# A change to a kernel

A Trainium2 kernel in raw Bass. Each change is traced through the code before it is run; then its result is given, and at the end why.

## The inputs

From the reference program:

~~~python
D_MODEL = 1024
BATCH = 1
SEQ = 2048
DEPTH = 1
CTX_LEN = 256
GRID_W = 64
SSD_HEADS = 8
SSD_HEAD_DIM = 64
SSD_WIDTH = SSD_HEADS * SSD_HEAD_DIM
SSD_GROUPS = 2
SSD_STATE = 64
SSD_CONV = 5
SSD_CHUNK = 128
SSD_XBC = SSD_WIDTH + 2 * SSD_GROUPS * SSD_STATE
DT_MIN = 0.001
DT_MAX = 0.1
GLA_HEADS = 4
GLA_KEY_DIM = 64
GLA_VAL_DIM = 128
GLA_QK = GLA_HEADS * GLA_KEY_DIM
GLA_WIDTH = GLA_HEADS * GLA_VAL_DIM
GLA_GATE_RANK = 16
GLA_GATE_NORM = 16.0
GLA_CHUNK = 64
MIX_WIDTH = SSD_WIDTH + GLA_WIDTH
IN_DIM = SSD_WIDTH + SSD_XBC + SSD_HEADS + 2 * GLA_QK + 2 * GLA_WIDTH + GLA_GATE_RANK
N_EXPERTS = 32
N_EXPERT_GROUPS = 8
EXPERTS_PER_GROUP = N_EXPERTS // N_EXPERT_GROUPS
TOP_K = 2
EXPERT_FF = 512
MOE_BLOCK = 128
NORM_EPS = 1e-6
kernel_name = 'hybrid_ssd_gla_moe_prefix_dit'
~~~

The reference program's inputs, by name, type and shape:

~~~text
x: float32 [1, 2048, 1024]
c: float32 [1, 1024]
ctx: float32 [1, 256, 1024]
c_ctx: float32 [1024]
w_mod: float32 [1, 1024, 6144]
b_mod: float32 [1, 6144]
norm1_g: float32 [1, 1024]
norm2_g: float32 [1, 1024]
w_in: float32 [1, 1024, 2840]
conv_w: float32 [1, 5, 768]
conv_b: float32 [1, 768]
dt_bias_f: float32 [1, 8]
dt_bias_b: float32 [1, 8]
a_log_f: float32 [1, 8]
a_log_b: float32 [1, 8]
d_skip: float32 [1, 8]
ssd_norm_g: float32 [1, 512]
gk_up_f: float32 [1, 16, 256]
gk_bias_f: float32 [1, 256]
gk_up_b: float32 [1, 16, 256]
gk_bias_b: float32 [1, 256]
gla_norm_g: float32 [1, 128]
w_out: float32 [1, 1024, 1024]
w_router: float32 [1024, 32]
router_bias: float32 [32]
w_gate: float32 [1, 32, 1024, 512]
w_up: float32 [1, 32, 1024, 512]
w_down: float32 [1, 32, 512, 1024]
final_norm_g: float32 [1024]
~~~

## The kernel

This version passes the check below. Parts that the changes do not touch are left out, as marked.

~~~python
from contextlib import ExitStack
import concourse.bass as bass
from concourse import mybir
ALU = mybir.AluOpType
ACT = mybir.ActivationFunctionType
F32 = mybir.dt.float32
I32 = mybir.dt.int32
AX = mybir.AxisListType.X
P = 128
D = 1024
KT = D // P
SEQ = 2048
# ... lines 13 to 17 left out
LT = SEQ // P
# ... lines 19 to 71 left out
def build(nc, A, out, debug=()):
# ... lines 73 to 84 left out
    with ExitStack() as top:
# ... lines 86 to 95 left out
        route = {
            "logits": keep("logits", [P, LT, NE]), "gate": keep("gate", [P, LT, 2]),
# ... lines 98 to 247 left out
def projection(nc, A, C, w, w_loaded, cond, sel, tok_rec, feat_rec):
# ... lines 249 to 255 left out
    with ExitStack() as ctx:
# ... lines 257 to 277 left out
        rstd = sb("rstd", [P, 2])
# ... lines 279 to 401 left out
        def _(pool):
# ... lines 403 to 405 left out
            def head(it, use, buf, is_ctx):
# ... lines 407 to 412 left out
                pool.tensor_tensor(rstd[:, :], ss[:, :, 0], ss[:, :, 1], ALU.add).then_inc(rstd_done, 1)
                hold(pool, rstd_done, it * 3 + 1, pool_held)
                pool.tensor_scalar(rstd[:, :], rstd[:, :], 1.0 / D, EPS, ALU.mult, ALU.add).then_inc(rstd_done, 1)
                pool.wait_ge(rstd_done, it * 3 + 2)
                pool.tensor_tensor(rstd[:, :], rstd[:, :], mhalf[:, :], ALU.pow).then_inc(rstd_done, 1)
# ... lines 418 to 519 left out
        def _(dve):
# ... lines 521 to 525 left out
            def head(it, use, buf, is_ctx):
                dve.wait_ge(rstd_done, it * 3 + 3)
                for s in range(2):
                    i = dve.tensor_scalar(xg[:, s, :], xg[:, s, :], rstd[:, s:s + 1], None, ALU.mult)
# ... lines 530 to 610 left out
def chunks(nc, A, C, w_hi, w_lo, tok_rec, feat_rec, back_state, fwd_chunk, qk_rec, a_rows):
# ... lines 612 to 614 left out
    with ExitStack() as ctx:
# ... lines 616 to 750 left out
        def _(pe):
# ... lines 752 to 778 left out
            def products(i):
# ... lines 780 to 784 left out
                for d, ssd, first, second, sc, done in ((1, b02[:, 0:256], b02[:, 256:512], b1[:, 0:256], b1[:, 256:256 + P], back_ps),
# ... lines 786 to 799 left out
                    mm.then_inc(done, 1)
# ... lines 801 to 903 left out
def mixer(nc, A, C, w_hi, w_lo, route, tok_rec, feat_rec, back_state, fwd_chunk, qk_rec, a_rows, x_mid, h_rows):
# ... lines 905 to 908 left out
    with ExitStack() as ctx:
# ... lines 910 to 933 left out
        ssm, ssx = sb("ssm", [P, 8]), sb("ssx", [P, 1])
        rs, rsx = sb("rs", [P, 8]), sb("rsx", [P, 1])
        py, po, at, tr = ps("py"), ps("po"), ps("at"), ps("tr")
# ... lines 937 to 945 left out
        lag_done, seg_done, seg_exp, m_ready = (sem(n) for n in ("lag_done", "segments", "segment_exp", "decayed_scores"))
# ... lines 947 to 949 left out
        o_sq, o_rs, o_normed, o_done = (sem(n) for n in ("o_square", "o_rstd", "o_normed", "o_gated"))
        mt_ps, hi_done, lo_done, op_ps = (sem(n) for n in ("m_transposed", "m_hi_done", "m_lo_done", "out_product"))
        x_added, x_sq, x_rs, xs_done, rows_added = (
            sem(n) for n in ("x_added", "x_square", "x_rstd", "x_scaled", "rows_added"))
        xt_ps, xt_done, log_ps, log_done = (sem(n) for n in ("x_transposed", "xT_done", "logits_product", "logits_done"))
# ... lines 955 to 958 left out
        def _(sp):
            for t in range(CT):
                sp.dma_start(fch[t][:, 0:FC_A], fwd_chunk[t][:, 0:FC_A]).then_inc(ctx_loaded, 16)
            sp.dma_start(skip[:, :], A["d_skip"].to_broadcast([P, SH])).then_inc(setup, 16)
            sp.dma_start(w_rt[:, :, :], A["w_router"].rearrange("(k p) e -> p k e", p=P)).then_inc(setup, 16)
            def load_abc(t):
                sp.dma_start(abc[:, :, :, :].rearrange("p d h i -> p (d h i)"),
                             a_rows[t + CT:t + CT + 1].rearrange("a d h i -> a (d h i)").to_broadcast([P, 2 * SH * P])).then_inc(abc_loaded, 16)
            def load_cs(t):
                for g in range(2):
                    for d in range(2):
                        sp.dma_start(cs[64 * g:64 * g + 64, d, :, :].rearrange("p h i -> p (h i)"),
                                     a_rows[t + CT, d:d + 1, 4 * g:4 * g + 4, :].rearrange("a h i -> a (h i)").to_broadcast([64, 4 * P])).then_inc(cs_loaded, 16)
            def load(t):
                b = t % 2
                if t < 2:
                    sp.wait_ge(next_done, t + 1)
                sp.dma_start(fch[b][:, :], fwd_chunk[t + CT]).then_inc(rec_loaded[b], 16)
                sp.dma_start(qks[b][:, :, :, :].rearrange("p a b c -> p (a b c)"), qk_rec[t + CT]).then_inc(rec_loaded[b], 16)
                sp.dma_start(cT[b][:, :], feat_rec[t + CT][:, P:2 * P]).then_inc(rec_loaded[b], 16)
                sp.dma_start(rec[b][:, :], tok_rec[t + CT][:, T_X:T_GF]).then_inc(rec_loaded[b], 16)
                sp.dma_start(bst[b][:, :, :].rearrange("p a b -> p (a b)"), back_state[t + CT]).then_inc(rec_loaded[b], 16)
            def load_zg(t):
                sp.dma_start(zg[t % 2][:, :, :].rearrange("p a b -> p (a b)"), tok_rec[t + CT][:, T_Z:T_LEN]).then_inc(zg_loaded[t % 2], 16)
            def load_x(t):
                sp.dma_start(x1[t % 2][:, :], x_t[t]).then_inc(x_loaded[t % 2], 16)
            load_abc(0)
            load_cs(0)
            load(0)
            load_zg(0)
            for t in range(2):
                load_x(t)
            for n in range(LT + 1):
                now, before, _ = tiles(n)
                if now is not None and now + 1 < LT:
                    sp.wait_ge(lag_done, 4 * now + 4)
                    load_abc(now + 1)
                    if before is not None:
                        sp.wait_ge(o_ps, before + 1)
                        sp.wait_ge(next_done, before + CT + 1)
                    load(now + 1)
                    if before is not None:
                        sp.wait_ge(o_done, before + 1)
                    load_zg(now + 1)
                    sp.wait_ge(y_ps, now + 1)
                    load_cs(now + 1)
                if before is not None:
                    sp.wait_ge(x_added, 2 * before + 2)
                    sp.dma_start(x_mid_t[before], x1[before % 2][:, :]).then_inc(x1_stored[before % 2], 16)
                if before is not None and before + 2 < LT:
                    sp.wait_ge(xs_done, before + 1)
                    sp.wait_ge(x_sq, before + 1)
                    sp.wait_ge(x1_stored[before % 2], 16 * (before // 2 + 1))
                    load_x(before + 2)
            for b in range(2):
                sp.wait_ge(x1_stored[b], 16 * (LT // 2))
        @block.gpsimd
        def _(pool):
            pool.memset(mhalf[:, :], -0.5).then_inc(eps_done, 1)
            pool.wait_ge(eps_done, 1)
            pool.wait_ge(spread_done, 4)
            pool.wait_ge(setup, 32)
            def spread(out, x, by):
                return pool.tensor_tensor(out.rearrange("p (h c) -> p h c", h=SH), x.rearrange("p (h c) -> p h c", h=SH),
                                          by.unsqueeze(2).to_broadcast([P, SH, SP_]), ALU.mult)
            def weighted(t):
                r = rec[t % 2]
                pool.wait_ge(rec_loaded[t % 2], 80 * (t // 2 + 1))
                if t:
                    pool.wait_ge(y_ps, t)
                    pool.wait_ge(y_sum, t)
                for d in range(2):
                    spread(xd[:, d, :], r[:, 0:SW], r[:, M_DT + SH * d:M_DT + SH * (d + 1)]).then_inc(xd_done, 1)
                spread(xD[:, :], r[:, 0:SW], skip[:, :]).then_inc(xd_done, 1)
            eps = [0]
            def rstd(to, of, w, square, done, n):
                pool.wait_ge(square, n)
                pool.tensor_scalar(to, of, EPS, None, ALU.add).then_inc(eps_added, 1)
                eps[0] += 1
                pool.wait_ge(eps_added, eps[0])
                pool.tensor_tensor(to, to, mhalf[:, 0:w], ALU.pow).then_inc(done, 1)
# ... lines 1040 to 1054 stand in the diff
                    if before:
                        pool.wait_ge(xs_done, before)
                    rstd(rsx[:, :], ssx[:, :], 1, x_sq, x_rs, before + 1)
                    pool.wait_ge(xs_done, before + 1)
                    pool.wait_ge(rows_filled, 16 * min(before + 2, LT))
                    pool.dma_start(h_t[before], xs[:, :], accum_op=ALU.add).then_inc(rows_added, 16)
            pool.wait_ge(rows_added, 16 * LT)
        @block.scalar
        def _(act):
            def split_m(t, n):
                act.wait_ge(mt_ps, 2 * t + n + 1)
                act.activation(m_hi[:, 4 * n:4 * n + 4, :], tr[:, n, :].rearrange("p (a b) -> p a b", a=4), ACT.Copy).then_inc(hi_done, 1)
            def decays(t, g):
                act.wait_ge(seg_done, 2 * t + g + 1)
                act.activation(E[:, 4 * g:4 * g + 4, :], E[:, 4 * g:4 * g + 4, :], ACT.Exp).then_inc(seg_exp, 1)
            def inter_decays(t):
                act.wait_ge(cs_loaded, 64 * t + 64)
                act.activation(cs[:, :, :, :], cs[:, :, :, :], ACT.Exp).then_inc(cs_exp, 1)
            def turned_x(t):
                if t:
                    act.wait_ge(log_ps, t)
                for n in range(2):
                    act.wait_ge(xt_ps, 2 * t + n + 1)
                    act.activation(xsT[:, 4 * n:4 * n + 4, :], at[:, n, :].rearrange("p (a b) -> p a b", a=4), ACT.Copy).then_inc(xt_done, 1)
            def squares_y(t):
                act.wait_ge(y_gated, t + 1)
# ... lines 1081 to 1086 stand in the diff
                act.activation(m[:, 0:SW], m[:, 0:SW], ACT.Copy, scale=rs[:, 4:5]).then_inc(y_done, 1)
            def squares_x(t):
                act.wait_ge(x_added, 2 * t + 2)
# ... lines 1090 to 1102 stand in the diff
                                   accum_out=ssm[:, h:h + 1]).then_inc(o_sq, 1)
            decays(0, 0)
            decays(0, 1)
            inter_decays(0)
# ... lines 1107 to 1120 stand in the diff
                        inter_decays(now + 1)
                if before is not None:
                    squares_x(before)
        @block.tensor
        def _(pe):
            for n, part in enumerate((4, 3)):
                if n:
                    pe.wait_ge(spread_done, 2 * n)
                for j in range(KT):
                    mm = pe.matmul(tr[:, j // 4, P * (j % 4):P * (j % 4 + 1)], mod[:, part * KT + j, 0:1].to_broadcast([P, P]), ident[:, :],
                                   start=True, stop=True)
                mm.then_inc(spread_ps, 1)
            pe.wait_ge(setup, 32)
            for k in range(KT):
                mm = pe.matmul(po[:, 0, 0:NE], mod[:, 3 * KT + k, 0:1].to_broadcast([P, P]), w_rt[:, k, :], start=(k == 0), stop=(k == KT - 1))
            mm.then_inc(shift_ps, 1)
            pe.wait_ge(spread_done, 4)
            pe.wait_ge(shift_done, 1)
            def turned_m(t, n):
                pe.wait_ge(o_done if n else y_done, t + 1)
                if t:
                    pe.wait_ge(x_added, 2 * (t - 1) + n + 1)
                for j in range(4):
                    mm = pe.transpose(tr[:, n, P * j:P * (j + 1)], m[:, P * (4 * n + j):P * (4 * n + j + 1)], ident[:, :])
                mm.then_inc(mt_ps, 1)
            def turned_x(t):
                pe.wait_ge(xs_done, t + 1)
                pe.wait_ge(am_done, min(2 * (t + 2) + 2, 2 * LT))
                for n in range(2):
                    for j in range(4):
                        mm = pe.transpose(at[:, n, P * j:P * (j + 1)], xs[:, P * (4 * n + j):P * (4 * n + j + 1)], ident[:, :])
                    mm.then_inc(xt_ps, 1)
            def project(t, ks):
                if ks[0] == 0:
                    pe.wait_ge(hi_done, 2 * t + 2)
                    pe.wait_ge(lo_done, 2 * t + 2)
                for k in ks:
                    for i, (a, w) in enumerate(((m_hi, w_hi), (m_hi, w_lo), (m_lo, w_hi))):
                        for n in range(2):
                            mm = pe.matmul(tr[:, n, :], a[:, k, :], w[:, k, 512 * n:512 * (n + 1)], start=(k == 0 and i == 0),
                                           stop=(k == KT - 1 and i == 2))
                            if k == KT - 1 and i == 2:
# ... lines 1163 to 1169 stand in the diff
            def ssd(t):
                h_f, h_b = st[t % 2], bst[t % 2]
                pe.wait_ge(m_ready, 4 * t + 4)
                pe.wait_ge(xd_done, 3 * t + 2)
                if t:
                    pe.wait_ge(y_sum, t)
                for h in range(SH):
                    for d in range(2):
                        pe.matmul(py[:, h // 4, 64 * (h % 4):64 * (h % 4) + 64], M[:, d, h, :], xd[:, d, 64 * h:64 * h + 64],
                                  start=(d == 0 and h % 4 == 0), stop=False, skip_group_check=True)
                pe.wait_ge(cs_done, t + 1)
                pe.wait_ge(next_done, t + CT)
                for d, h_in in enumerate((h_f, h_b)):
                    for hh in range(4):
                        for g in range(2):
                            h = 4 * g + hh
                            mm = pe.matmul(py[:, h // 4, 64 * (h % 4):64 * (h % 4) + 64], cs[64 * g:64 * g + 64, d, hh, :],
                                           h_in[64 * g:64 * g + 64, 0, 64 * hh:64 * hh + 64], start=False, stop=(d == 1),
                                           skip_group_check=True)
                mm.then_inc(y_ps, 1)
            def attn(t):
                qd, ki = qks[t % 2][:, 0, :, :], qks[t % 2][:, 1, :, :]
                pe.wait_ge(rec_loaded[t % 2], 80 * (t // 2 + 1))
                if t:
                    pe.wait_ge(am_done, 2 * t)
                if t >= 3:
                    pe.wait_ge(xt_done, 2 * (t - 3) + 2)
                for dp in range(4):
                    for hh in range(2):
                        mm = pe.matmul(at[:, hh, P * dp:P * (dp + 1)], ki[64 * hh:64 * hh + 64, dp, :], qd[64 * hh:64 * hh + 64, dp, :],
                                       start=True, stop=True)
                mm.then_inc(at_ps, 1)
            def gla(t):
                r, qd = rec[t % 2], qks[t % 2][:, 0, :, :]
                pe.wait_ge(am_done, 2 * t + 2)
                pe.wait_ge(mid_done, t + CT + 1)
# ... lines 1206 to 1213 stand in the diff
                        for d in range(2):
                            pe.matmul(po[:, hh, P * pair:P * (pair + 1)], am[:, hh, 2 * d + pair, :], r[:, M_V + GV * h:M_V + GV * (h + 1)],
                                      start=(d == 0), stop=False, skip_group_check=True)
                    for d, s_in in enumerate((st[t % 2], bst[t % 2])):
                        for c in range(2):
                            for hh in range(2):
                                mm = pe.matmul(po[64 * c:64 * c + 64, hh, P * pair:P * (pair + 1)],
                                               qd[64 * hh:64 * hh + 64, 2 * d + pair, 64 * c:64 * c + 64],
                                               s_in[64 * hh:64 * hh + 64, 1 + c, P * pair:P * (pair + 1)],
                                               start=False, stop=(d == 1), skip_group_check=True)
# ... lines 1224 to 1246 stand in the diff
            for n, spread in enumerate((scale_bc, shift_bc)):
                dve.wait_ge(spread_ps, n + 1)
                for h in range(2):
                    dve.tensor_copy(spread[:, 512 * h:512 * h + 512], tr[:, h, :]).then_inc(spread_done, 1)
            dve.wait_ge(shift_ps, 1)
            dve.tensor_copy(rt_shift[:, :], po[:, 0, 0:NE]).then_inc(shift_done, 1)
            for b in range(2):
                dve.memset(st[b][:, :, :], 0.0).then_inc(zeroed, 1)
            dve.wait_ge(zeroed, 2)
            dve.wait_ge(spread_done, 4)
            dve.wait_ge(shift_done, 1)
            def state_mid(i, t):
                f, now = fch[i % 2], st[i % 2]
                if i:
                    dve.wait_ge(next_done, i)
                for pair in range(2):
                    c = slice(P * pair, P * (pair + 1))
                    op = dve.scalar_tensor_tensor(out=now[:, 2, c], in0=now[:, 1, c], scalar=f[:, FC_DEC + 4 + 2 * pair:FC_DEC + 5 + 2 * pair],
                                                  in1=f[:, 256 + P * pair:256 + P * (pair + 1)], op0=ALU.mult, op1=ALU.add)
                op.then_inc(mid_done, 1)
            def state_next(i, t):
                f, now, nxt = fch[i % 2], st[i % 2], st[(i + 1) % 2]
                if t is not None and t:
                    dve.wait_ge(o_ps, t)
                dve.tensor_tensor(nxt[:, 0, :].rearrange("p (h c) -> p h c", h=4), now[:, 0, :].rearrange("p (h c) -> p h c", h=4),
                                  f[:, FC_DEC:FC_DEC + 4].unsqueeze(2).to_broadcast([P, 4, SP_]), ALU.mult).then_inc(decayed, 1)
                dve.wait_ge(mid_done, i + 1)
                for pair in range(2):
                    c = slice(P * pair, P * (pair + 1))
                    dve.scalar_tensor_tensor(out=nxt[:, 1, c], in0=now[:, 2, c], scalar=f[:, FC_DEC + 5 + 2 * pair:FC_DEC + 6 + 2 * pair],
                                             in1=f[:, 512 + P * pair:512 + P * (pair + 1)], op0=ALU.mult, op1=ALU.add)
                dve.wait_ge(decayed, i + 1)
                dve.tensor_tensor(nxt[:, 0, :], nxt[:, 0, :], f[:, 0:256], ALU.add).then_inc(next_done, 1)
            dve.wait_ge(ctx_loaded, 16 * CT)
            for i in range(CT):
                state_mid(i, None)
                state_next(i, None)
            def segment(t, g):
                f = fch[t % 2]
                hs = slice(4 * g, 4 * g + 4)
                if g == 0:
                    dve.wait_ge(abc_loaded, 16 * t + 16)
                    dve.wait_ge(rec_loaded[t % 2], 80 * (t // 2 + 1))
                if t:
                    dve.wait_ge(m_ready, 4 * t)
                def lag(out, d):
                    a = f[:, FC_A + SH * d + 4 * g:FC_A + SH * d + 4 * g + 4].unsqueeze(2).to_broadcast([P, 4, P])
                    dve.tensor_tensor(out, abc[:, d, hs, :], a, ALU.subtract).then_inc(lag_done, 1)
                lag(E[:, hs, :], 0)
                if t or g:
                    dve.wait_ge(seg_done, 2 * t + g)
                lag(other[:, :, :], 1)
                dve.wait_ge(lag_done, 4 * t + 2 * g + 2)
                dve.tensor_tensor(E[:, hs, :], E[:, hs, :], other[:, :, :], ALU.min).then_inc(seg_done, 1)
            def decayed_scores(t):
                scm = qks[t % 2][:, 2, :, :].rearrange("p (d g) i -> p d g i", d=2)
                if t:
                    dve.wait_ge(y_ps, t)
                for g in range(2):
                    dve.wait_ge(seg_exp, 2 * t + g + 1)
                    for d in range(2):
                        dve.tensor_tensor(M[:, d, 4 * g:4 * g + 4, :], E[:, 4 * g:4 * g + 4, :],
                                          scm[:, d, g, :].unsqueeze(1).to_broadcast([P, 4, P]), ALU.mult).then_inc(m_ready, 1)
            def decayed_c(t):
                dve.wait_ge(cs_exp, t + 1)
                v = cs[:, :, :, :].rearrange("p d h i -> p (d h) i")
                dve.tensor_tensor(v, cT[t % 2][:, :].unsqueeze(1).to_broadcast([P, 8, P]), v, ALU.mult).then_inc(cs_done, 1)
            def split_m(t, n):
                dve.wait_ge(hi_done, 2 * t + n + 1)
                dve.tensor_tensor(m_lo[:, 4 * n:4 * n + 4, :], tr[:, n, :].rearrange("p (a b) -> p a b", a=4),
                                  m_hi[:, 4 * n:4 * n + 4, :].bitcast(F32), ALU.subtract).then_inc(lo_done, 1)
            def logits(t):
                dve.wait_ge(log_ps, t + 1)
                dve.tensor_tensor(route["logits"][:, t, :], po[:, 0, 256:256 + NE], rt_shift[:, :], ALU.add).then_inc(log_done, 1)
            def masked_attn(t):
                if t:
                    dve.wait_ge(o_ps, t)
                for hh in range(2):
                    dve.wait_ge(at_ps, t + 1)
                    mask = incl_bd[:, :, :].unsqueeze(2).to_broadcast([P, 2, 2, P])
                    dve.tensor_tensor(am[:, hh, :, :].rearrange("p (d a) b -> p d a b", d=2),
                                      at[:, hh, :].rearrange("p (d a b) -> p d a b", d=2, a=2), mask, ALU.mult).then_inc(am_done, 1)
            def gated_y(t):
                dve.wait_ge(y_ps, t + 1)
                dve.wait_ge(xd_done, 3 * t + 3)
                if t:
                    dve.wait_ge(mt_ps, 2 * (t - 1) + 1)
                dve.tensor_tensor(m[:, 0:SW].rearrange("p (g c) -> p g c", g=2), py[:, :, 0:256], xD[:, :].rearrange("p (g c) -> p g c", g=2), ALU.add).then_inc(y_sum, 1)
                dve.wait_ge(y_sum, t + 1)
                dve.wait_ge(zg_loaded[t % 2], 16 * (t // 2 + 1))
                dve.tensor_tensor(m[:, 0:SW], m[:, 0:SW], zg[t % 2][:, 0, :], ALU.mult).then_inc(y_gated, 1)
            def residual(t):
                dve.wait_ge(x_loaded[t % 2], 16 * (t // 2 + 1))
                for n in range(2):
                    dve.wait_ge(op_ps, 2 * t + n + 1)
                    dve.tensor_tensor(x1[t % 2][:, 512 * n:512 * n + 512], tr[:, n, :], x1[t % 2][:, 512 * n:512 * n + 512],
                                      ALU.add).then_inc(x_added, 1)
            def scaled_x(t):
                if t:
                    dve.wait_ge(xt_ps, 2 * t)
                    dve.wait_ge(rows_added, 16 * t)
                dve.wait_ge(x_rs, t + 1)
                dve.scalar_tensor_tensor(out=xs[:, :], in0=x1[t % 2][:, :], scalar=rsx[:, :], in1=scale_bc[:, :],
                                         op0=ALU.mult, op1=ALU.mult).then_inc(xs_done, 1)
            def gated_o(t):
                if t:
                    dve.wait_ge(mt_ps, 2 * (t - 1) + 2)
                dve.wait_ge(o_rs, t + 1)
                dve.tensor_tensor(m[:, SW:D].rearrange("p (a b c) -> p b a c", a=2, b=2), po[:, :, 0:256].rearrange("p b (a c) -> p b a c", a=2),
# ... lines 1356 to 1388 stand in the diff
def load_part(sp, A, weights, w_loaded, n, e, place):
    sp.dma_start(weights[n][:, place, :].rearrange("p a (k f) -> p (a k) f", k=FF // P if n == 2 else KT),
                 A[("w_gate", "w_up", "w_down")[n]][0][e].rearrange("(k p) f -> p k f", p=P)).then_inc(w_loaded[n], 16)
def slots(nc, A, C, route, slot_tok, weights, w_loaded, x_mid, h_rows):
    logits, plan = route["logits"], route["plan"]
    with ExitStack() as ctx:
        sem = Names(nc, ctx, "slt")
        def sb(name, shape, dt=F32):
            return ctx.enter_context(nc.sbuf_tensor(f"{name}_r", shape, dt))
        def ps(name, shape):
            return ctx.enter_context(nc.psum_tensor(f"{name}_r", shape, F32))
        s, sel, selm, eq = (sb(n, [P, LT, NE]) for n in ("sig", "sel", "selm", "eq"))
        hot = [sb(f"hot{j}", [P, LT, NE]) for j in range(2)]
        both, base = sb("both", [P, LT, NE]), sb("base", [P, LT, NE])
        bias = sb("bias", [P, NE])
        hi, lo = sb("hi", [P, LT * NG, 2]), sb("lo", [P, LT * NG, 2])
        gscore, geq, goff = (sb(n, [P, LT, NG]) for n in ("gscore", "geq", "goff"))
        t1, t2 = sb("t1", [P, LT * NG]), sb("t2", [P, LT * NG])
        down_g, down_e = sb("down_g", [P, NG]), sb("down_e", [P, NE])
        best = sb("best", [P, LT])
        wsum = sb("wsum", [P, LT])
        prior = sb("prior", [P, LT + 1, NE])
        limits = sb("limits", [P, 16])
        over = sb("over", [P, NE, 16])
        nblk, bend, bstart = sb("nblk", [P, NE]), sb("bend", [P, NE]), sb("bstart", [P, NE])
        diag, ncol, lec = sb("diag", [NE, NE]), sb("ncol", [NE, 1]), sb("lec", [NE, NE])
        past = sb("past", [1, TAB, NE])
        blk, eb = (sb(n, [1, TAB]) for n in ("blk", "eb"))
        due, more = sb("due", [1, TAB]), sb("more", [1, TAB])
        last = sb("last", [1, 1])
        bnum = sb("bnum", [1, TAB])
        npf = sb("npf", [1, MAXB // 2])
        slot_f = sb("slot_f", [P, LT, 2])
        zero_i = sb("zero_i", [P, TAB * 16], I32)
        slot_rec = sb("slot_rec", [P, LT, 2, 16], I32)
        spare = sb("spare", [P, D])
        excl, tot, pb = ps("excl", [P, LT, NE]), ps("tot", [P, LT, NE]), ps("pb", [P, 512])
        bias_loaded, made, sig_done, both_done, ranks_ps, lec_done, bend_ps, slot_done, cleared, scattered, chain = (
            sem(n) for n in ("bias_loaded", "made", "sigmoid_done", "both_done", "ranks_product", "lec_done", "bend_product",
                             "slots_done", "table_cleared", "scattered", "chain"))
        plan_done, spare_written = sem("plan_done"), sem("spare_written")
        block = ctx.enter_context(nc.Block())
        @block.sync
        def _(sp):
            sp.dma_start(bias[:, :], A["router_bias"].rearrange("(a e) -> a e", a=1).to_broadcast([P, NE])).then_inc(bias_loaded, 16)
            for n in range(3):
                load_part(sp, A, weights, w_loaded, n, 0, slice(0, 1))
            for n in range(3):
                sp.wait_ge(w_loaded[n], 16)
                load_part(sp, A, weights, w_loaded, n, 1, slice(1, 2))
        @block.scalar
        def _(act):
            act.activation(s[:, :, :], logits[:, :, :], ACT.Sigmoid).then_inc(sig_done, 1)
        @block.tensor
        def _(pe):
            pe.wait_ge(both_done, 1)
            pe.matmul(excl[:, :, :], C["lt"][:, :], both[:, :, :], start=True, stop=True)
            pe.matmul(tot[:, :, :], C["ones"][:, :], both[:, :, :], start=True, stop=True).then_inc(ranks_ps, 1)
            pe.wait_ge(lec_done, 1)
            pe.matmul(pb[:, 0:NE], C["ones"][0:NE, :], lec[:, :], start=True, stop=True).then_inc(bend_ps, 1)
        @block.gpsimd
        def _(pool):
            pool.iota(down_g[:, :], pattern=[[-1, NG]], base=NG, channel_multiplier=0,
                      allow_small_or_imprecise_dtypes=True).then_inc(made, 1)
            pool.iota(down_e[:, :], pattern=[[-1, NE]], base=NE, channel_multiplier=0,
                      allow_small_or_imprecise_dtypes=True).then_inc(made, 1)
            pool.iota(limits[:, :], pattern=[[P, 16]], base=0, channel_multiplier=0,
                      allow_small_or_imprecise_dtypes=True).then_inc(made, 1)
            pool.iota(bnum[:, :], pattern=[[1, TAB]], base=0, channel_multiplier=0,
                      allow_small_or_imprecise_dtypes=True).then_inc(made, 1)
            pool.iota(slot_rec[:, :, :, :], pattern=[[P, LT], [0, 2], [0, 16]], base=0, channel_multiplier=1).then_inc(made, 1)
            pool.iota(zero_i[:, :], pattern=[[0, TAB * 16]], base=SEQ, channel_multiplier=1).then_inc(made, 1)
            pool.memset(spare[:, :], 0.0).then_inc(made, 1)
            pool.wait_ge(made, 7)
            pool.dma_start(x_mid[SEQ:SEQ + P, :], spare[:, :]).then_inc(spare_written, 16)
            pool.dma_start(h_rows[SEQ:SEQ + P, :], spare[:, :]).then_inc(spare_written, 16)
            pool.dma_start(slot_tok.rearrange("(b p) c -> p b c", p=P), zero_i[:, :].rearrange("p (b c) -> p b c", c=16)).then_inc(cleared, 16)
            pool.wait_ge(cleared, 16)
            pool.wait_ge(slot_done, 1)
            for t in range(LT):
# ... lines 1469 to 1474 left out
        def _(dve):
            done = [0]
            def then(ins):
                done[0] += 1
                ins.then_inc(chain, 1)
                dve.wait_ge(chain, done[0])
# ... lines 1481 to 1556 left out
            then(dve.tensor_scalar(more[:, :], eb[:, :], 1.0, float(NE - 1), ALU.add, ALU.min))
            then(dve.tensor_copy(plan[:, PL_NEXT:PL_NEXT + TAB], more[:, :]))
            then(dve.memset(due[:, 0:1], 0.0))
            then(dve.tensor_tensor(due[:, 1:TAB], eb[:, 1:TAB], eb[:, 0:TAB - 1], ALU.not_equal))
            then(dve.tensor_scalar(more[:, :], eb[:, :], float(NE - 1), None, ALU.is_lt))
            then(dve.tensor_tensor(due[:, :], due[:, :], more[:, :], ALU.mult))
# ... lines 1563 to 1883 left out
~~~

## The check

Each version is built for the chip and then run in the instruction-level simulator with its race detector on. The run must end, and the outputs must be finite and agree with the reference within bounds. A version can fail by a data race, a semaphore race, a deadlock, NaN or inf, wrong values, a read of memory that it has not written, or a refusal by the build. The simulator fills memory that was never written with NaN and refuses most reads of bytes that still belong to an earlier tile.

## Change 1, to the kernel above

~~~diff
--- before.py
+++ after.py
@@ -1040,15 +1040,14 @@
             weighted(0)
             for n in range(LT + 1):
                 now, before, _ = tiles(n)
-                if before is not None:
-                    if before:
-                        pool.wait_ge(o_normed, before)
-                    rstd(rs[:, 0:4], ssm[:, 0:4], 4, o_sq, o_rs, 4 * before + 4)
                 if now is not None:
                     pool.dma_start(h_t[now], shift_bc[:, :]).then_inc(rows_filled, 16)
                     if now:
                         pool.wait_ge(y_done, now)
                     rstd(rs[:, 4:5], ssm[:, 4:5], 1, y_sq, y_rs, now + 1)
+                    if now:
+                        pool.wait_ge(o_normed, now)
+                    rstd(rs[:, 0:4], ssm[:, 0:4], 4, o_sq, o_rs, 4 * now + 4)
                     if now + 1 < LT:
                         weighted(now + 1)
                 if before is not None:
@@ -1081,6 +1080,8 @@
                 if t:
                     act.wait_ge(y_rs, t)
                     act.wait_ge(o_sq, 4 * t)
+                if t >= 2:
+                    act.wait_ge(x_sq, t - 1)
                 act.activation(junk[:, 0:SW], m[:, 0:SW], ACT.Square, scale=SW ** -0.5, accum_out=ssm[:, 4:5]).then_inc(y_sq, 1)
             def normed_y(t):
                 act.wait_ge(y_rs, t + 1)
@@ -1090,13 +1091,12 @@
                 if t:
                     act.wait_ge(x_rs, t)
                 act.wait_ge(y_sq, min(t + 2, LT))
-                act.wait_ge(o_sq, 4 * t + 4)
+                act.wait_ge(o_sq, 4 * min(t + 2, LT))
                 act.activation(junk[:, :], x1[t % 2][:, :], ACT.Square, scale=D ** -0.5, accum_out=ssx[:, :]).then_inc(x_sq, 1)
             def squares_o(t):
                 act.wait_ge(o_ps, t + 1)
                 if t:
                     act.wait_ge(o_rs, t)
-                    act.wait_ge(x_sq, t)
                 act.wait_ge(y_sq, t + 1)
                 for h in range(GH):
                     act.activation(junk[:, GV * h:GV * (h + 1)], po[:, h % 2, P * (h // 2):P * (h // 2 + 1)], ACT.Square, scale=GV ** -0.5,
@@ -1107,14 +1107,15 @@
             for n in range(LT + 2):
                 now, before, done = tiles(n)
                 if before is not None:
-                    squares_o(before)
                     split_m(before, 0)
                     split_m(before, 1)
+                if now is not None:
+                    squares_y(now)
+                    squares_o(now)
+                    normed_y(now)
                 if done is not None:
                     turned_x(done)
                 if now is not None:
-                    squares_y(now)
-                    normed_y(now)
                     if now + 1 < LT:
                         decays(now + 1, 0)
                         decays(now + 1, 1)
@@ -1163,7 +1164,7 @@
                                 mm.then_inc(op_ps, 1)
             def router(t):
                 pe.wait_ge(xt_done, 2 * t + 2)
-                pe.wait_ge(o_normed, min(t + 2, LT))
+                pe.wait_ge(o_normed, min(t + 3, LT))
                 for k in range(KT):
                     mm = pe.matmul(po[:, 0, 256:256 + NE], xsT[:, k, :], w_rt[:, k, :], start=(k == 0), stop=(k == KT - 1))
                 mm.then_inc(log_ps, 1)
@@ -1206,8 +1207,8 @@
                 if t:
                     pe.wait_ge(o_normed, t)
                     pe.wait_ge(o_sq, 4 * t)
-                if t >= 2:
-                    pe.wait_ge(log_done, t - 1)
+                if t >= 3:
+                    pe.wait_ge(log_done, t - 2)
                 for pair in range(2):
                     for hh in range(2):
                         h = 2 * pair + hh
@@ -1224,23 +1225,20 @@
                 mm.then_inc(o_ps, 1)
             for n in range(LT + 2):
                 now, before, done = tiles(n)
-                if before is not None:
-                    turned_m(before, 0)
                 if now is not None:
                     attn(now)
                     ssd(now)
                 if before is not None:
+                    turned_m(before, 0)
                     turned_m(before, 1)
+                if now is not None:
+                    gla(now)
                 if done is not None:
                     turned_x(done)
                 if before is not None:
-                    project(before, range(0, 4))
+                    project(before, range(KT))
                 if done is not None:
                     router(done)
-                if before is not None:
-                    project(before, range(4, KT))
-                if now is not None:
-                    gla(now)
         @block.vector
         def _(dve):
             incl_bd = C["incl_bd"]
@@ -1356,33 +1354,35 @@
                                   rs[:, 0:4].rearrange("p (a b) -> p b a", b=2).unsqueeze(3).to_broadcast([P, 2, 2, GV]), ALU.mult).then_inc(o_normed, 1)
                 dve.wait_ge(o_normed, t + 1)
                 dve.tensor_tensor(m[:, SW:D], m[:, SW:D], zg[t % 2][:, 1, :], ALU.mult).then_inc(o_done, 1)
-            def front(t):
-                segment(t, 0)
-                segment(t, 1)
-                decayed_scores(t)
-                decayed_c(t)
-            front(0)
+            segment(0, 0)
+            segment(0, 1)
+            decayed_scores(0)
+            decayed_c(0)
             for n in range(LT + 2):
                 now, before, done = tiles(n)
+                more = now is not None and now + 1 < LT
                 if now is not None:
                     masked_attn(now)
-                if before is not None:
-                    split_m(before, 0)
-                    gated_o(before)
-                if now is not None:
                     state_mid(now + CT, now)
                     state_next(now + CT, now)
                 if before is not None:
+                    split_m(before, 0)
                     split_m(before, 1)
                 if now is not None:
                     gated_y(now)
-                if done is not None:
-                    logits(done)
-                if now is not None and now + 1 < LT:
-                    front(now + 1)
+                if more:
+                    segment(now + 1, 0)
+                    segment(now + 1, 1)
+                if now is not None:
+                    gated_o(now)
+                if more:
+                    decayed_scores(now + 1)
+                    decayed_c(now + 1)
                 if before is not None:
                     residual(before)
                     scaled_x(before)
+                if done is not None:
+                    logits(done)
 TAB = MAXB + 4
 PL_ORDER, PL_PAR, PL_NEXT, PL_LOAD, PL_PAIRS = 0, TAB, 2 * TAB, 3 * TAB, 4 * TAB
 PL_LEN = PL_PAIRS + 1
~~~

### Trace

1. The hunks, in order.
 - Pool: the `rs[:, 0:4]` rstd moves from tile `before` to tile `now`, after the y rstd. It touches `rs`, `ssm`, `o_sq`, `o_normed`, `o_rs`.
 - `squares_y`: gains `x_sq >= t - 1` for t >= 2 (`junk`).
 - `squares_x`: its `o_sq` threshold rises to `4 * min(t + 2, LT)`. `squares_o` loses its `x_sq` wait.
 - ACT loop: `split_m(before)`, then squares_y, squares_o, normed_y of `now`, then `turned_x(done)`.
 - `router`: `o_normed` threshold becomes `min(t + 3, LT)`.
 - `gla`: the `log_done` wait becomes t - 2, from t = 3 (`po`).
 - PE loop: attn, ssd, turned_m 0 and 1, gla, turned_x, whole project, router.
 - DVE loop: `gated_o` takes `now`, `front` is split up, and `logits(done)` moves from before the segments to the very end.

 Names: CT = 2, LT = 16. The definition of `tiles` is left out; from its use, now = n, before = n-1, done = n-2, each when in 0..15.

2. Pool at n = 0: `o_sq >= 4`. squares_o(0) needs `o_ps >= 1` from gla(0), which PE reaches in trip 0. At n = 5: `y_done >= 5`, `y_sq >= 6`, `o_normed >= 5` (gated_o(4), DVE trip 4), `o_sq >= 24` (ACT trip 5). `rs[:, 0:4]` is overwritten only after gated_o(4) has read it. `ssm[:, 0:4]` is rewritten by squares_o(5) after `o_rs >= 5`. At n = 16 only the x branch runs.

3. Does `junk` stay ordered? ACT's order is squares_y(5), squares_o(5), squares_x(4), squares_y(6).
 - squares_o(5) waits `y_sq >= 6`.
 - squares_x(4) waits `y_sq >= 6` and `o_sq >= 24`.
 - squares_y(6) waits `x_sq >= 5`, which is squares_x(4).
 - For t = 1 the last writer is squares_o(0), met by `o_sq >= 4`; for t = 2 it is squares_x(0), met by `x_sq >= 1`.
 - squares_x(15) asks for 64, the final count.

 The removed wait is replaced by the one in squares_y on the same queue.

4. Is there a wait cycle in a middle trip, n = 5?
 - PE: attn(5) and ssd(5) need trip 4's work: `am_done >= 10`, `m_ready >= 24`, `cs_done >= 6`, `y_sum >= 5`. turned_m(4, 0/1) needs `y_done >= 5`, `o_done >= 5`, `x_added >= 7` and 8 (residual(3), DVE trip 4). gla(5) needs `am_done >= 12`, `mid_done >= 8`, `o_normed >= 5`, `log_done >= 3` (logits(2), DVE trip 4). turned_x(3) needs `xs_done >= 4` (trip 4).
 - ACT: split_m(4) needs turned_m(4); squares_o(5) needs gla(5); turned_x(3) needs PE's turned_x(3) and `log_ps >= 3` (router(2), PE trip 4).
 - DVE: masked_attn(5), state steps, split_m(4), gated_y(5), segment(6), then gated_o(5), which needs `o_rs >= 6`. None of this needs router(3) or project(4).
 - PE's router(3) then needs `o_normed >= 6`, and that gated_o has no dependence on it. residual(4) needs project(4), which precedes router(3).
 - SP's load(6) needs `o_ps >= 5` and `next_done >= 7`; load_zg(6) needs `o_done >= 5`; load_cs(6) needs `y_ps >= 6`. All come from earlier work.

 No cycle appears. At n = 16 and 17 the caps `LT` and `2 * LT` are reachable.

5. `m`, `m_hi` and `tr`. gated_o(5) overwrites `m[:, SW:D]` after `mt_ps >= 10`, which is turned_m(4, 1). gated_y(5) waits `mt_ps >= 9`. split_m(4) overwrites `m_hi` after `mt_ps`; those transposes follow project(3) on PE, and the Trainium skill (TensorE: Matmul & The Clock Gate) says matmuls start and complete in program order. turned_m overwrites `tr` after residual via `x_added`, and project follows `hi_done` and `lo_done`. Nothing is exposed here.

6. `at`: attn(5) waits `xt_done >= 6`, which is turned_x(2), issued in PE trip 4. turned_x(3) waits `am_done >= 12`. At n = 17 no attn stands between turned_x(14) and turned_x(15), but router(14) on PE already waited `xt_done >= 30`. Ordered.

7. `po` against gated_o and squares_o: gla(6) waits `o_normed >= 6` and `o_sq >= 24`. router(3) writes `po[:, 0, 256:288]` only after `o_normed >= 6`, so after gated_o(5) has read bank 0. Router's `start=True` clears bits in that bank when gla(5) is already finished.

8. `po` against logits. router(t) rewrites the same 32 columns that `logits(t-1)` reads through `po[:, 0, 256:256 + NE]`. What orders router(t) after logits(t-1)? Neither router wait names `log_done`.
 - Middle: router(3) in PE trip 5 follows gla(5), which waited `log_done >= 3`, so logits(2) is finished.
 - router(14), n = 16: no gla(16). project(15) before it waits `lo_done >= 32`, from split_m(15, 1) in DVE trip 16, which follows logits(13) at the end of DVE trip 15. Ordered through the DVE queue, a strict FIFO.
 - router(15), n = 17: no gla and no project. PE runs only turned_x(15) and router(15).

9. The waits left in PE trip 17 are `xs_done >= 16`, `am_done >= 32`, `xt_done >= 32` and `o_normed >= 16`. The last producer on DVE is scaled_x(15) in trip 16. In the new DVE loop trip 16 ends with `residual(before)`, `scaled_x(before)`, then `logits(done)`, which is logits(14). So `xs_done = 16` is signalled before logits(14) is issued. ACT's turned_x(15) waits only `log_ps >= 15` and `xt_ps`; `log_ps` says that router(14) wrote, not that DVE read. `log_done >= 15` is waited for by nobody, since the last gla(15) asked for 13. Before the change logits stood ahead of residual and scaled_x, so `xs_done >= 16` covered it.

10. The finding: router(15)'s matmuls into `po` bank 0 and the DVE read in logits(14) have no ordering path. In time, logits(14) probably finishes first, since eight transposes and two ACT copies precede router(15). The order is still only timing. The Trainium skill (PSUM) wants PSUM guarded by semaphore per bank and quadrant, because a TensorE write against a VectorE read there is a collision. A detector that follows semaphores has nothing joining the two.

11. Remaining places, briefly. `zg`: load_zg(n+1) waits `o_done >= n`, after gated_o(n-1). `xsT`: ACT waits `log_ps >= t`. State buffers keep `o_ps >= t` in state_next. No new operand form or allocation appears.

12. Weighing: no deadlock and no stale `junk`, `m` or `rs` was found. The one fault is the tail pair router(15) and logits(14) on `po` bank 0, an unordered PSUM access left by moving `logits` behind `scaled_x`. The expected failure is a data race reported near the end of the mixer; values would likely be right.

Verdict before the run: it fails with a data race (chance of passing: 10 in 100).

### Result

The version failed with a data race.

~~~text
PsumBankConflict: PSUM bank conflict (core 0): PE WRITE(po_m) and the earlier DVE READ(po_m) both use PSUM bank 2, partitions 0-31, and nothing orders them: the earlier instruction is DVE instruction #1262 and engine PE is only synchronized with DVE instructions through #1261.
Prior Instruction I-10775 : DVE TensorTensor wait:S[mix_logits_product]>=15 out=[dt.float32@logits_set+448:[[512, 128], [1, 32]]] in=[dt.float32@po_m_set+256:[[1024, 128], [1, 32]], dt.float32@rt_shift_m_set:[[32, 128], [1, 32]]] op=AluOpType.add  update:S[mix_logits_done]++1
Current Instruction I-9707 :  PE Matmult wait:S[mix_o_normed]>=16 out=[dt.float32@po_m_set+256:[[1024, 128], [1, 32]]] in=[dt.float32@w_rt_m_set:[[256, 128], [1, 32]], dt.float32@xsT_m_set:[[1024, 128], [1, 128]]] start_tensor_calc=True stop_tensor_calc=False tile_size=(128, 128) tile_position=(0, 0) 
~~~

## Trying a fix

Steps 8 to 10 found it: the unordered read is logits(14), which waits `mix_logits_product` >= 15, DVE instruction #1262; router(15), with `mix_o_normed` >= 16, is synchronized only through #1261. The router must wait for the previous tile's `log_done`, whatever the DVE order.

~~~diff
--- before.py
+++ after.py
@@ -1166,4 +1166,6 @@
                 pe.wait_ge(xt_done, 2 * t + 2)
                 pe.wait_ge(o_normed, min(t + 3, LT))
+                if t:
+                    pe.wait_ge(log_done, t)
                 for k in range(KT):
                     mm = pe.matmul(po[:, 0, 256:256 + NE], xsT[:, k, :], w_rt[:, k, :], start=(k == 0), stop=(k == KT - 1))
~~~

router(15) now waits `log_done` >= 15, so logits(14) has read bank 2 first. logits(14) needs router(14) and the DVE work of trip 16, including residual(15), whose project(15) precedes router(15) on PE, so no cycle arises. Through router(13) `gla` already waited for the same count. logits(t) itself needs router(t), so it cannot raise the count early. The remaining risk is a second fault at a line not printed. Chance of passing: 90 in 100.

The patched version passed the check.

The patched version passed: `router(15)` now follows `logits(14)`, and the check showed no deadlock and no second fault; it was not run on a chip. The patch cures the fault and keeps the change's loop orders. It adds order only for `router(15)`; earlier routers were covered through `gla` or `project`. "The router must wait" is too strong: by the code, `logits(done)` moved back ahead of `residual(before)` would also order the pair, at the cost of that part of the change.

## Why change 1 failed

The rule that decides the case is in the message, "nothing orders them", and in the Trainium skill's PSUM page: guard PSUM by semaphore per bank and quadrant. That page says overlap on a chip raises `PSUM_COLLISION` and can return wrong data. Whether the two overlap there is not run.

In the passing kernel `logits(14)` stood before `scaled_x(15)` on the DVE queue, so `xs_done >= 16` covered it.

The trace in hindsight. Steps 8 and 9 decided it, and they hold: trip 17 has neither `gla` nor `project`, and `xs_done` can reach 16 before `logits(14)` is issued. The recount agrees: 15 − 2 = 13 for the last `log_done` wait, 2 × 15 + 2 = 32 for `xt_done`, min(18, 16) = 16 for `o_normed`.

The failing run settles that no other path joined PE to `logits(14)`. The patched version's pass settles, for the check, the doubts on `junk`, `m`, `at` and deadlock, since it differs from the failing version only by the added wait. Step 10's "probably finishes first" was a guess and stays not run. The bounds of `tiles` rest on left-out lines, inferred from use.

To carry over. When a reader moves behind the instruction whose semaphore used to cover it, recheck the next writer of what it reads (in PSUM, of the same bank and quadrant) in every trip, and above all in the last pipeline trips, where the stages whose waits also covered it no longer run.
